# A change to a kernel

A Trainium2 kernel in raw Bass. Each change is traced through the code before it is run; then its result is given, and at the end why.

## The inputs

From the reference program:

~~~python
D_MODEL = 1024
BATCH = 1
SEQ = 512
DEPTH = 1
CHUNK = 64
Q_BLOCK = 128
EPS = 1e-6
DN_HEADS = 8
DN_DK = 128
DN_DV = 128
DN_CONV = 4
MLA_HEADS = 8
MLA_NOPE = 128
MLA_ROPE = 64
MLA_DV = 128
MLA_KV_RANK = 256
ROPE_THETA = 10000.0
D_FF = 2816
FFN_CONV = 3
DN_QK = DN_HEADS * DN_DK
DN_V = DN_HEADS * DN_DV
MLA_QD = MLA_HEADS * (MLA_NOPE + MLA_ROPE)
MLA_VD = MLA_HEADS * MLA_DV
IN_SPLITS = (DN_QK, DN_QK, DN_V, DN_V, DN_HEADS, DN_HEADS, MLA_QD, MLA_KV_RANK, MLA_ROPE, D_MODEL, D_MODEL)
D_IN = DN_QK * 2 + DN_V * 2 + DN_HEADS * 2 + MLA_QD + MLA_KV_RANK + MLA_ROPE + 2 * D_MODEL
HEAD_DIM = 64
RWKV_HEADS = 8
RWKV_WIDTH = RWKV_HEADS * HEAD_DIM
ATT_HEADS = 8
ATT_WIDTH = ATT_HEADS * HEAD_DIM
IDX_HEADS = 8
IDX_DIM = 64
DECAY_RANK = 64
AAA_RANK = 64
GATE_RANK = 128
MAX_TOPK = 256
D_FF_2 = ((8 * D_MODEL // 3 + 255) // 256) * 256
NORM_EPS = 1e-6
LNX_EPS = 64e-5
RWKV_COLS = 3 * RWKV_WIDTH + DECAY_RANK + AAA_RANK + GATE_RANK
ATT_COLS = 3 * ATT_WIDTH
def setup_inputs(seed=0):
    out = dict(first_inputs(seed))
    for name, value in second_inputs(seed + 1).items():
        if name != "x":
            out[name + "_2"] = value
    return out
def setup_inputs(seed=0):
    import zlib
    import numpy as np
    out = dict(_drawn_inputs(seed))
    spreads = {}
    factors = {'norm1_w': 7.674,
     'dn_norm_w': 8.0,
     'mla_kv_norm_w': 8.0,
     'mla_w_uk': 2.77,
     'mla_q_norm_w': 8.0,
     'mla_k_norm_w': 8.0,
     'norm2_w': 18.355,
     'ffn_conv_b': 25.565,
     'w_decay_up_2': 70.848,
     'k_k_2': 200.0,
     'k_a_2': 12.707,
     'lnx_g_2': 200.0,
     'lnx_b_2': 200.0,
     'norm1_g_2': 5.786,
     'w0_2': 26.568,
     'r_k_2': 6.86,
     'w_o_att_2': 23.841,
     'norm2_g_2': 64.0}
    for name, (base, spread) in spreads.items():
        noise = np.random.default_rng([zlib.crc32(name.encode()), seed]).standard_normal(out[name].shape)
        drawn = base * np.exp(spread * noise) if base else spread * noise
        out[name] = __import__('jax').numpy.asarray(drawn.astype(out[name].dtype))
    for name, factor in factors.items():
        out[name] = (out[name] * factor).astype(out[name].dtype)
    return out
~~~

## The kernel

This version passes the check below. Parts that the changes do not touch are left out, as marked.

~~~python
from contextlib import ExitStack
from itertools import chain
import numpy as np
import concourse.bass as bass
from concourse import mybir
F32 = mybir.dt.float32
F32R = mybir.dt.float32r
I32 = mybir.dt.int32
ALU = mybir.AluOpType
ACT = mybir.ActivationFunctionType
AX_X = mybir.AxisListType.X
P = 128
S = 512
D = 1024
KD = D // P
# ... lines 16 to 27 left out
LOW = -3e38
PANEL = 2048
SLOTS = 3
# ... lines 31 to 34 left out
class Jobs:
    def __init__(self):
        self.bank_of, self.use_of, self.last = {}, {}, {}
        self.turns, self.uses = {}, [0] * 8
        self.steps, self.open = 0, []
        self.panels, self.release, self.part = {}, [], []
    def begin(self, key, banks):
        n = self.turns.get(banks, 0)
        self.turns[banks] = n + 1
        b = banks[n % len(banks)]
        self.bank_of[key], self.use_of[key] = b, self.uses[b]
        self.uses[b] += 1
        self.open.append(key)
    def end(self, key, part):
        if key is None:
            key = self.open.pop()
        elif key in self.open:
            self.open.remove(key)
        self.steps += 1
        self.last[key] = self.steps
        if part is not None:
            self.last[key + (part,)] = self.steps
    def panel(self, stage, i):
        if (stage, i) not in self.panels:
            self.panels[stage, i] = len(self.panels)
            self.release.append(0)
            self.part.append(0)
        return self.panels[stage, i]
class Counting:
    def wait_ge(self, *wanted):
        pass
# ... lines 66 to 115 left out
ALL_BANKS, CHAIN_BANKS, DENSE_BANKS = tuple(range(8)), tuple(range(6)), (6, 7)
# ... lines 117 to 133 left out
def build(nc, a):
    jobs = Jobs()
    last, panels, panel_release, panel_part = jobs.last, jobs.panels, jobs.release, jobs.part
# ... lines 137 to 140 left out
    with ExitStack() as ctx:
# ... lines 142 to 144 left out
        def sem(name):
            if name not in sems:
                sems[name] = ctx.enter_context(nc.semaphore(name))
            return sems[name]
        with nc.sbuf_tensor("xT", [P, KD, S], F32) as xT:
# ... lines 150 to 153 left out
        with nc.sbuf_tensor("raw", [P, SLOTS, PANEL], F32) as raw:
            pass
        WL = sb("WL", [P, SLOTS, PANEL], F32R)
        with nc.sbuf_tensor("ar", [P, 50, S], F32) as ar:
# ... lines 158 to 163 left out
        modT = sb("modT", [P, 48])
        amp = sb("amp", [P, 2, KD])
# ... lines 166 to 169 left out
        st = sb("st", [P, 64])
# ... lines 171 to 176 left out
        pe_done = sem("pe_done")
        bank_read = [sem(f"bank{b}_read") for b in range(8)]
        panel_in = [sem(f"panel_in{s}") for s in range(SLOTS)]
# ... lines 180 to 183 left out
        def pst(name, i=0):
            return ps[:, bank(name, i), :]
# ... lines 186 to 196 left out
        def filled(eng, name, i=0):
            ahead(eng, name, i)
            eng.wait_ge(pe_done, last[name, i])
        def read(name, i=0):
            return bank_read[bank(name, i)], use(name, i) + 1
        def emptied(eng, name, i=0):
            ahead(eng, name, i)
            eng.wait_ge(*read(name, i))
        def linker(eng, chain):
            n = [0]
            def link(ins, s=None, value=None):
                if s is None:
                    n[0] += 1
                    s, value = chain, n[0]
                ins.then_inc(s, 1)
                eng.wait_ge(s, value)
            return link
        def tile(i):
            if i == EXTRA:
                return extra[:]
            if i >= 50:
                return (wide[:, 0, :], trig[:, 0, :], trig[:, 1, :], wide[:, 3, :])[i - 50]
            return ar[:, i, :]
        def tileR(i):
            return arR[:, i, :]
        def parts_in(high, low):
            return lambda k: (tileR(high[k]), tileR(low[k]))
        def h_mix(k):
            return hH[:, k, :], xL[:, k, :]
        def h_ff(k):
            return hH[:, k, :], tileR(H_LOW + k)
# ... lines 228 to 264 left out
        def spare(i):
            part = ar[:, 48 + i, :] if i < 2 else wide[:, i - 2, :] if i < 6 else trig[:, i - 6, :]
            return part.rearrange("p (h c) -> p h c", c=P)
# ... lines 268 to 283 left out
        def tok(which, t, lo=0, n=8):
            return sm4[:, which, t, lo:lo + n]
        SQUARES, RW_SQUARES = (19, 48), (24, 24)
        RS_K, QR_SQUARE, KSQ = (15, 48, 51, 52), (10, 15, 48, EXTRA), (14, 49, 10, EXTRA)
        KRW_SWAP, QR_SWAP, INDEX_SWAP, AQ_SWAP, AK_SWAP = 14, 44, 7, 12, 35
        Q_LOG, Q_SCALE = 0, 1
        SPLIT_AT = {"ckv": 0, "o_dn": 2, "o_mla": 10, "mix": 18, "y_rw": 26, "o_dsa": 30, "merged": 34}
        def part_ready(which, name, k):
            return sem(f"operand_{which}"), SPLIT_AT[name] + k + 1
# ... lines 293 to 298 stand in the diff
            def begin(name, i=0, banks=ALL_BANKS):
                if counting:
                    jobs.begin((name, i), banks)
                if use(name, i):
                    pe.wait_ge(bank_read[bank(name, i)], use(name, i))
            def end(ins, job=None, part=None):
                if counting:
                    jobs.end(job, part)
                ins.then_inc(pe_done, 1)
            def done_with(stage, i):
                if counting:
                    n = panels[stage, i]
                    panel_release[n] = jobs.steps
                    panel_part[n] = panel_part[n] or jobs.steps
            def panel(stage, i=0, width=256):
                n = jobs.panel(stage, i)
                pe.wait_ge(panel_low, n + 1)
                return [x[:, n % SLOTS, :].rearrange("p (k c) -> p k c", c=width) for x in (WH, WL)]
            def product(out, lhs, rhs, first, final):
                mm(out, lhs[0], rhs[0], start=first, stop=False)
                mm(out, lhs[0], rhs[1], start=False, stop=False)
                return mm(out, lhs[1], rhs[0], start=False, stop=final)
            def project(stage, src, jobs, ready=None, kt=KD, per=2, i0=0, banks=ALL_BANKS):
                for i in range(i0, i0 + jobs):
                    w = panel(stage, i // per, PANEL // kt)
                    begin(stage, i, banks)
                    for k in range(kt):
                        if ready and i == 0:
                            pe.wait_ge(*ready(k))
                        ins = product(pst(stage, i), [x[:, k, (i % per) * P:(i % per + 1) * P] for x in w], src(k), k == 0, k == kt - 1)
                    end(ins)
                    done_with(stage, i // per)
# ... lines 331 to 333 left out
            def project_by_k(jobs, src, ready, kt=KD, per=2):
                ws = [panel(stage, i // per, PANEL // kt) for stage, i in jobs]
                for stage, i in jobs:
                    begin(stage, i)
                def weights(j, k):
                    c = slice((jobs[j][1] % per) * P, (jobs[j][1] % per + 1) * P)
                    return [x[:, k, c] for x in ws[j]]
                last_of = [None] * len(jobs)
                for k in range(kt + 1):
                    if k < kt:
                        pe.wait_ge(*ready("high", k))
                        for j, (stage, i) in enumerate(jobs):
                            high_products(pst(stage, i), weights(j, k), src(k), k == 0)
                    if k:
                        pe.wait_ge(*ready("low", k - 1))
                        for j, (stage, i) in enumerate(jobs):
                            last_of[j] = mm(pst(stage, i), weights(j, k - 1)[0], src(k - 1)[1], start=False, stop=(k == kt))
                for (stage, i), ins in zip(jobs, last_of):
                    end(ins, (stage, i))
                    done_with(stage, i // per)
            def woven(stage, src, count, i0=0):
                for i in range(i0, i0 + count):
                    w = panel(stage, i // 2)
                    begin(stage, i, DENSE_BANKS)
                    for k in range(KD):
                        ins = product(pst(stage, i), [x[:, k, (i % 2) * P:(i % 2 + 1) * P] for x in w], src(k), k == 0, k == KD - 1)
                        if k == KD - 1:
                            end(ins)
                            done_with(stage, i // 2)
# ... lines 363 to 369 left out
            def tokens(x, t):
                return [part[:, t * P:(t + 1) * P] for part in x]
            def column_sums(name, i, squares, waits=(), sel="ones", banks=ALL_BANKS):
                begin(name, i, banks)
                for k, sq in enumerate(squares):
                    if k < len(waits):
                        pe.wait_ge(*waits[k])
                    ins = mm(pst(name, i), sel[k] if isinstance(sel, list) else const(sel), sq,
                             start=(k == 0), stop=(k == len(squares) - 1))
                end(ins)
# ... lines 380 to 382 left out
            def attention(name, units, score, value, smt, ptt, dense):
                n = len(units)
                for u in range(n + 2):
# ... lines 386 to 399 left out
                            begin((name, "turn", i), banks=CHAIN_BANKS)
                            for kt in range(qt + 1):
                                c = slice(kt * P, (kt + 1) * P)
                                ins = turn(pst((name, "turn", i))[:, c], tile(smt[i % 4])[:, c], const("ident"))
                            end(ins)
                    if u >= 2:
                        p, qt = units[u - 2]
                        for j in range(2):
                            emptied(pe, (name, "turn", 2 * (u - 2) + j))
# ... lines 409 to 419 stand in the diff
                        w = panel("down" + sfx, 3 * p + s)
                        nk = min(8, NF - 8 * s)
                        if p == 0:
                            pe.wait_ge(sem("gated_low" + sfx), min(8 * s + 8, NF))
                        for m, i in enumerate(jobs):
                            if s == 0:
                                begin("down" + sfx, i)
                            for k in range(nk):
                                kk = 8 * s + k
                                g = (tileR(G_HIGH + kk), tileR(G_LOW + kk)) if kk < NG else (hH[:, kk - NG, :], tileR(G_REST + kk - NG))
                                ins = product(pst("down" + sfx, i), [x[:, k, m * P:(m + 1) * P] for x in w], g, kk == 0, kk == NF - 1)
                            end(ins, ("down" + sfx, i), s)
                            done_with("down" + sfx, 3 * p + s)
            def block_1():
                def ada_rows(i):
                    pe.wait_ge(ada_in[i], 16)
                    begin("ada_rows", i)
                    for k in range(KD):
                        q = slice(32 * (k % 4), 32 * (k % 4) + 32)
                        ins = mm(pst("ada_rows", i)[q, :], st[:, k:k + 1].to_broadcast([P, 32]), tile(ADA_BASE[i] + k), start=(k < 4), stop=(k >= 4))
                    end(ins)
                def ada_columns(i):
                    emptied(pe, "ada_rows", i)
                    begin("ada", i)
                    for m in range(4):
                        ins = mm(pst("ada", i)[:, m:m + 1], tile(29 + i)[:, m * P:(m + 1) * P], st[:, 61:62], start=True, stop=True)
# ... lines 446 to 452 left out
                def first_projections(j, lo, hi):
                    i = QKV_ORDER[j]
                    w = panel("qkv", i // 2)
# ... lines 456 to 458 left out
                    for k in range(lo, hi + 1):
                        if k < hi:
                            if j == 0:
                                pe.wait_ge(*norm_step("high", "rms1", k))
                            high_products(out, [x[:, k, c] for x in w], h_mix(k), k == 0)
                        if k > lo:
                            if j == 0:
                                pe.wait_ge(*norm_step("low", "rms1", k - 1))
                            ins = mm(out, w[0][:, k - 1, c], h_mix(k - 1)[1], start=False, stop=(k == KD))
                    if hi == KD:
                        end(ins, ("qkv", i))
                        done_with("qkv", i // 2)
# ... lines 471 to 473 left out
                column_sums("rms1", 0, [tile(i) for i in (0, 6, 7)],
                            [norm_step("added", "rms1"), norm_step("squares", "rms1", 6), norm_step("squares", "rms1", 7)],
# ... lines 476 to 491 left out
                def unit_sums(g):
                    for n in range(4 * g, 4 * g + 4):
                        column_sums("l2", n, [tile(24 + n % 4)], [(sem("l2_sq"), n + 1)], banks=ALL_BANKS if g < 2 else SUM_BANKS)
# ... lines 495 to 650 left out
                for h in range(H):
                    column_sums("onorm", h, [tile(24 + h % 4)], [(sem("onorm_sq"), h + 1)], banks=(6, 7, 0, 2, 1, 4, 5))
# ... lines 653 to 664 left out
                column_sums("kvn", 0, [tile(12), tile(13)], [(sem("kv_sq"), i + 1) for i in range(2)])
# ... lines 666 to 681 left out
                w = panel("ukv", 0, D)
                latent = parts_in(CKV_HIGH, [CKV, CKV + 1])
                pe.wait_ge(*part_ready("low", "ckv", 1))
                for h in range(H):
                    begin("uk", h)
                    for k in range(2):
                        ins = product(pst("uk", h), [x[:, k, h * P:(h + 1) * P] for x in w], latent(k), k == 0, k == 1)
                    end(ins)
                done_with("ukv", 0)
                narrow_turn("qss", ("qss", 0), tile(MV + 7), H)
                w = panel("ukv", 1, D)
                for i in range(8):
                    t, half = i // 2, i % 2
                    begin("mv", i)
                    for k in range(2):
                        ins = product(pst("mv", i), tokens(latent(k), t), [x[:, k, half * S:(half + 1) * S] for x in w], k == 0, k == 1)
                    end(ins)
                    if i == 7:
                        done_with("ukv", 1)
                    if i % 4 == 3:
                        for h in range(i - 3, i + 1):
                            column_sums("kss", h, [tile(KSQ[h % 4])], [(sem("k_sq"), h + 1)])
# ... lines 704 to 726 left out
                          chain(woven("gate_dn0", h_mix, 2, 2), woven("gate_mla0", h_mix, 4), woven("gate_dn1", h_mix, 2)))
                for fb in range(2):
                    if fb:
                        project("gate_dn1", h_mix, 2, i0=2)
                    project(f"y_dn{fb}", parts_in(O_DN_HIGH, range(V0, V0 + 8)), 4, lambda k: part_ready("low", "o_dn", k))
                    if fb:
                        project("gate_mla1", h_mix, 4)
                    project(f"y_mla{fb}", parts_in(O_MLA_HIGH, range(QN, QN + 8)), 4, lambda k: part_ready("low", "o_mla", k))
# ... lines 735 to 742 stand in the diff
            def block_2():
                pe.wait_ge(consts_in, 16)
                column_sums("rms3", 0, [tile(i) for i in (42, 48, 49)],
                            [norm_step("added", "rms3"), norm_step("squares", "rms3", 6), norm_step("squares", "rms3", 7)])
                project_by_k([("wag", 0), ("rkv", 4)], h_mix, lambda part, k: norm_step(part, "rms3", k))
                project("rkv", h_mix, 1, i0=5)
                pe.wait_ge(small2_in, 16)
                pe.wait_ge(sem("lora_act"), 1)
# ... lines 751 to 759 left out
                for p in range(4):
                    column_sums("kkn", p, [tile(KK_T[p])], [(sem("kk_sq"), p + 1)], sel="same64")
# ... lines 762 to 790 left out
                def bonus(p):
                    column_sums("bon", p, [tile(KK_T[p])], [(sem("bonus_in"), p + 1)], sel="same64", banks=CHAIN_BANKS)
# ... lines 793 to 960 left out
                for p in range(4):
                    column_sums("gvar", p, [tile(36 + p)], [(sem("gn_sq"), p + 1)], sel="same64")
# ... lines 963 to 1015 left out
        def _(sp):
# ... lines 1017 to 1020 left out
            def load_panel(stage, i, n):
                if n >= SLOTS:
                    sp.wait_ge(pe_done, panel_release[n - SLOTS])
                dst, src = raw[:, n % SLOTS, :], a["panels"][PANEL_AT[stage] + i]
                if (stage, i) in NARROW_PART:
                    name, w = NARROW_PART[stage, i]
                    dst, src = (x.rearrange("p (k c) -> p k c", k=KD) for x in (dst, src))
                    sp.dma_start(dst[:, :, 0:w], a[name]).then_inc(panel_in[n % SLOTS], 16)
                    dst, src = dst[:, :, w:], src[:, :, w:]
                sp.dma_start(dst, src).then_inc(panel_in[n % SLOTS], 16)
# ... lines 1031 to 1034 left out
            sp.dma_start(xT[:], a["xT"]).then_inc(x_in, 16)
# ... lines 1036 to 1043 left out
            for (stage, i), n in panels.items():
# ... lines 1045 to 1084 left out
                if (stage, i) == ("wo", 0):
                    sp.wait_ge(pe_done, last["gate_mla1", 3])
                    sp.dma_start(xT[:], a["xT"]).then_inc(x_in, 16)
                if (stage, i) == ("rkv", 2):
                    for i in range(0, KD, 2):
                        emptied(sp, "down", i)
                        emptied(sp, "down", i + 1)
                        sp.dma_start(a["out"][:, i:i + 2, :], xT[:, i:i + 2, :]).then_inc(sem(f"x_kept{i // 2}"), 16)
                    sp.wait_ge(pe_done, last["rms3", 0])
# ... lines 1094 to 1097 left out
                if (stage, i) == ("wout", 0):
                    for j in range(KD // 2):
                        sp.wait_ge(sem(f"x_kept{j}"), 16)
                    sp.wait_ge(pe_done, last["gate_b", 7])
                    sp.dma_start(xT[:], a["out"]).then_inc(sem("x3_in"), 16)
            for i in range(0, KD, 2):
                sp.wait_ge(sem("y_out"), i + 2)
                sp.dma_start(a["out"][:, i:i + 2, :], xT[:, i:i + 2, :]).then_inc(out_sent, 16)
# ... lines 1106 to 1110 left out
        def _(act):
# ... lines 1112 to 1114 left out
            def split(value):
                while highs[0] < len(panel_release):
# ... lines 1117 to 1120 left out
                    act.wait_ge(panel_in[n % SLOTS], 16 * panel_loads(n))
                    link(nc.scalar.copy(WH[:, n % SLOTS, :], raw[:, n % SLOTS, :]), panel_high, n + 1)
            def high(dst, src, done, value):
                link(nc.scalar.copy(dst, src), done, value)
            def high_input(name, shift=None, part=(0, KD), stage=None):
                for i in range(*part):
                    if stage and i == 2:
                        ahead(act, *stage)
                    act.wait_ge(*norm_step("scaled", name, i))
                    if shift is None:
                        high(hH[:, i, :], tile(T_OF[name] + i % 4), *norm_step("high", name, i))
                    else:
                        link(af(hH[:, i, :], tile(T_OF[name] + i % 4), ACT.Identity, bias=shift(i)), *norm_step("high", name, i))
            def high_gated(sfx, i):
                if i < NG:
                    emptied(act, "up" + sfx, 4 * (i // 2) + 2 + i % 2)
                    high(tileR(G_HIGH + i), tile(i % 4), sem("gated_high" + sfx), i + 1)
            def high_rest(sfx):
                for i in range(NG, NF):
# ... lines 1140 to 1142 left out
                    high(hH[:, i - NG, :], tile(G_REST + i - NG), sem("gated_high" + sfx), i + 1)
            def squares(name, base, k=KD):
                for i in range(k):
                    link(af(tile(base + i), xT[:, i, :], ACT.Square), *norm_step("squares", name, i))
            def norm_squares(job, name, base):
                for i in range(KD):
                    if i < KD - 1:
                        emptied(act, job, i)
                    else:
                        logarithm_next()
                        act.wait_ge(*read(job, i))
                    link(af(tile(base + i), xT[:, i, :], ACT.Square), *norm_step("squares", name, i))
            def rstd(job, i, tmp, out, scale, done, value, bias="eps", power_bias=0.0):
                if job[:3] == "rms":
                    act.wait_ge(pe_done, last[job, i])
# ... lines 1158 to 1161 left out
            def logarithm_next():
                nc.scalar.preload_act_table_set("natural_log_exp_and_others")
# ... lines 1164 to 1173 left out
            def attention(name, units, scale, smt, ptt, out, before, between):
                n = len(units)
                for u in range(n + 2):
                    before(u)
                    if u < n:
# ... lines 1179 to 1182 left out
                        for j in range(2):
                            i = 2 * (u % 2) + j
                            ins = af(tile(smt[i])[:, 0:w], tile(smt[i])[:, 0:w], ACT.Exp, bias=st[:, i:i + 1],
                                     scale=scale(p, qt, j), accum_out=st[:, 4 + i:5 + i])
# ... lines 1187 to 1202 left out
            def gelu(sfx):
                for p in range(11):
                    for i in (2 * p, 2 * p + 1):
                        emptied(act, "up" + sfx, 4 * p + i % 2)
                        link(af(tile(i % 4), tile(i % 4), ACT.Gelu), sem("gelu" + sfx), i + 1)
# ... lines 1208 to 1224 left out
            def block_1():
                act.wait_ge(cols_in, 32)
                link(af(st[:, 0:8], cT[:], ACT.Silu), sem("silu_c"), 1)
# ... lines 1228 to 1341 left out
                logarithm_next()
# ... lines 1343 to 1351 left out
                for i in range(2):
                    link(af(tile(12 + i), tile(CKV + i), ACT.Square), sem("kv_sq"), i + 1)
                for i in range(12):
# ... lines 1355 to 1361 left out
                    else:
                        link(af(tile(QR_SQUARE[i - H]), pst("mq", i), ACT.Square), sem("qr_sq"), i - H + 1)
# ... lines 1364 to 1368 left out
                    if i == 3:
                        logarithm_next()
                        rstd("kvn", 0, tile(14), tile(15), 1.0 / RANK, sem("kv_rstd"), 1)
                        for k in range(2):
                            act.wait_ge(sem("ckv"), k + 1)
                            high(tileR(CKV_HIGH[k]), tile(CKV + k), *part_ready("high", "ckv", k))
                act.wait_ge(sem("kr_w"), 1)
                link(af(krope[:], krope[:], ACT.Square), sem("kr_sq"), 1)
# ... lines 1377 to 1381 left out
                logarithm_next()
                filled(act, "qss_turn")
                turned = pst("qss_turn")[:, 0:NT * H].rearrange("p (t h) -> p t h", h=H)
                link(af(sm4[:, Q_LOG, :, 0:H], turned, ACT.Ln, bias=col("eps"), scale=1.0 / 192), *read("qss_turn"))
                link(af(sm4[:, Q_SCALE, :, 0:H], sm4[:, Q_LOG, :, 0:H], ACT.Exp, bias=st[:, 58:59], scale=-0.5), sem("q_scale"), 1)
# ... lines 1387 to 1396 left out
                def mla_between(u):
                    if u in (5, 9, 13, 17):
                        for h in (u // 2 - 2, u // 2 - 1):
                            high(tileR(O_DN_HIGH[h]), tile(V0 + h), *part_ready("high", "o_dn", h))
# ... lines 1401 to 1408 left out
                for j, (name, m) in enumerate(WOVEN_GATES):
                    if j == 2:
                        for h in range(H):
                            high(tileR(O_MLA_HIGH[h]), tile(QN + h), *part_ready("high", "o_mla", h))
                    link(af(tile(GATE[name][m]), tile(GATE[name][m]), ACT.Sigmoid), sem("gate_ready"), j + 1)
                for n, (name, m) in enumerate([("gate_dn1", 2), ("gate_dn1", 3)] + [("gate_mla1", m) for m in range(4)]):
                    filled(act, name, m)
                    act.wait_ge(sem("gate_used"), n + 1)
                    link(af(tile(GATE[name][m]), pst(name, m), ACT.Sigmoid), *read(name, m))
                for i in range(KD):
                    if i >= 4:
                        ahead(act, "y_mla1", i - 4)
                    act.wait_ge(sem("mix"), i + 1)
# ... lines 1422 to 1428 stand in the diff
            def block_2():
                norm_squares("down", "rms3", 42)
                ahead(act, "down", KD - 1)
                rstd("rms3", 0, tile(38), tile(39), 1.0 / D, *norm_step("rstd", "rms3"))
                high_input("rms3")
                def key_parts(p):
                    emptied(act, "rkv", 4 + p)
                    link(af(tile(KK_T[p]), tile(KT + p), ACT.Square, scale=col("k_k", p)), sem("kk_sq"), p + 1)
                    link(nc.scalar.mul(tile(KAP + p), tile(KT + p), col("k_k", p)), sem("kap_scaled"), p + 1)
                def decays(p):
                    act.wait_ge(sem("g_cum"), p + 1)
                    gc = tile(40 + p)
                    link(af(tile(LD + p), tile(LD + p), ACT.Exp, scale=-RATE))
                    link(af(tile(EGC_T[p]), gc, ACT.Exp, scale=-RATE))
                    link(af(sm2[:, EC + 8 * p:EC + 8 * p + 8], gc[:, 63:S:64], ACT.Exp, scale=-RATE))
                    link(af(gc, gc, ACT.Exp, scale=RATE), sem("decays"), p + 1)
# ... lines 1445 to 1459 left out
                logarithm_next()
# ... lines 1461 to 1466 left out
                for p in range(4):
                    act.wait_ge(pe_done, last["kkn", p])
                    link(af(pst("kkn", p), pst("kkn", p), ACT.Ln, bias=st[:, 60:61], scale=float(2 ** 20)))
                    link(af(pst("kkn", p), pst("kkn", p), ACT.Exp, scale=-0.5, bias=col("ln1024")), sem("kk_rstd"), p + 1)
# ... lines 1471 to 1541 left out
                for p in range(4):
                    emptied(act, "gmean", p)
                    link(af(tile(36 + p), tile(RHO + p), ACT.Square), sem("gn_sq"), p + 1)
                logarithm_next()
                rstds("gvar", range(4), (40, 41, 42, 43), 1.0 / 64, sem("gn_rstd"), bias="lnx")
                for p in range(4):
# ... lines 1548 to 1550 left out
                    high(tileR(Y_HIGH[p]), tile(RHO + p), *part_ready("high", "y_rw", p))
# ... lines 1552 to 1578 left out
                def dsa_between(u):
                    if u in (5, 9, 13, 17):
                        p = u // 4 - 1
                        high(tileR(OA_HIGH[p]), tile(OA + p), *part_ready("high", "o_dsa", p))
# ... lines 1583 to 1591 left out
                for m in range(8):
                    ahead(act, "ya", m)
                    act.wait_ge(sem("merged"), m + 1)
                    high(tileR(MERGE_HIGH[m]), tile(MERGE + m), *part_ready("high", "merged", m))
                for i in range(KD):
                    if i < KD - 1:
                        emptied(act, "wout", i)
                    else:
                        logarithm_next()
                        act.wait_ge(*read("wout", i))
                    link(af(hH[:, i, :], xT[:, i, :], ACT.Identity, scale=col("norm2_2", i)), *norm_step("high", "rms4", i))
                    link(af(tile(i), xT[:, i, :], ACT.Square), *norm_step("squares", "rms4", i))
                ahead(act, "wout", 7)
                rstd("rms4", 0, tile(8), tile(RMS4_RSTD), 1.0 / D, *norm_step("rstd", "rms4"))
# ... lines 1606 to 1617 left out
                norm_squares("down_2", "rms5", 42)
                rstd("rms5", 0, tile(8), tile(9), 1.0 / D, *norm_step("rstd", "rms5"))
# ... lines 1620 to 1622 left out
        def _(dve):
            link = linker(dve, sem("dve_chain"))
            v = nc.vector
            tt, ts, stt = v.tensor_tensor, v.tensor_scalar, v.scalar_tensor_tensor
            def low(dst, src, high_part):
                return tt(dst, src, high_part.bitcast(F32), ALU.subtract)
            def low_part(name, k, t, base):
                dve.wait_ge(*part_ready("high", name, k))
                link(low(tileR(base + k), tile(base + k), tileR(t)), *part_ready("low", name, k))
            def lows(name, high_tiles, base):
                for k, t in enumerate(high_tiles):
                    low_part(name, k, t, base)
            def normed(name, rs, scale, shift, dst, kept=None, part=(0, KD)):
                dve.wait_ge(*norm_step("rstd", name))
                for i in range(part[0], part[1] + 2):
                    if i < part[1]:
                        link(stt(tile(T_OF[name] + i % 4), xT[:, i, :], scale(i), rs, ALU.mult, ALU.mult), *norm_step("scaled", name, i))
# ... lines 1640 to 1645 stand in the diff
                        if shift is None:
                            link(low(dst(j), t, h), *norm_step("low", name, j))
                        else:
                            link(stt(dst(j), t, shift(j), h.bitcast(F32), ALU.add, ALU.subtract), *norm_step("low", name, j))
            def causal_conv(job, i, out, taps, done, value, bias=None, tapped=None):
                src = pst(job, i)
                n = len(taps)
                if tapped:
                    dve.wait_ge(*tapped)
                else:
                    link(ts(out, src, taps[-1], bias, ALU.mult, ALU.add if bias is not None else ALU.bypass))
                for j in range(1, n):
                    ins = stt(out[:, j:S], src[:, 0:S - j], taps[n - 1 - j], out[:, j:S], ALU.mult, ALU.add)
# ... lines 1659 to 1662 left out
            def unit_inverses(low, temporary, squares, blocks_job, gathered):
                lower, unit = ar[:, low:low + 2, :], ps[:, DENSE_BANKS[0]:DENSE_BANKS[1] + 1, :]
                low3, unit3 = rows32(lower), rows32(unit)
                dve.wait_ge(sem(gathered), NT)
                for b in range(2):
                    link(v.transpose(low3[:, 16 * b:16 * b + 16, :], squares_by_column(squares[0], b)))
                for b in range(2):
                    filled(dve, blocks_job, b)
                    link(ts(unit[:, b, :], lower[:, b, :], -1.0, None, ALU.mult))
                link(v.memset(unit.rearrange("p a c -> p (a c)")[:, 0:1024:33], 1.0))
                yield
                for k in range(1, 31):
                    n = 31 - k
                    product = tile(temporary)[:, 0:n * k].rearrange("p (i j) -> p i j", j=k)
                    link(tt(product, low3[:, k + 1:32, k:k + 1].to_broadcast([P, n, k]), unit3[:, k:k + 1, 0:k].to_broadcast([P, n, k]), ALU.mult))
                    link(tt(unit3[:, k + 1:32, 0:k], unit3[:, k + 1:32, 0:k], product, ALU.subtract))
                    yield
                for b in range(2):
                    link(v.transpose(squares_by_column(squares[1], b), unit3[:, 16 * b:16 * b + 16, :]), *read(blocks_job, b))
# ... lines 1682 to 1685 left out
            def attention(name, units, negated, smt, bias, between):
                n = len(units)
                for u in range(n + 1):
                    if u >= 1:
# ... lines 1690 to 1693 left out
                        link(v.reciprocal(st[:, 12 + i:14 + i], st[:, 4 + i:6 + i]))
                        for j in range(2):
                            r, x = st[:, 12 + i + j:13 + i + j], tile(smt[i + j])[:, 0:w]
                            if j == 0:
                                link(ts(x, x, r, None, ALU.mult))
                            else:
                                link(ts(x, x, r, None, ALU.mult), sem(f"{name}_probs"), u)
                    if u < n:
                        p, qt = units[u]
                        w = (qt + 1) * P
                        for j in range(2):
# ... lines 1705 to 1708 left out
                            link(v.tensor_tensor_reduce(out=tile(smt[i])[:, 0:w], in0=pst((name, "scores", 2 * u + j))[:, 0:w], in1=bias(qt),
                                                        scale=1.0, scalar=LOW, op0=ALU.add, op1=ALU.max,
                                                        accum_out=st[:, 8 + i:9 + i]), *read((name, "scores", 2 * u + j)))
                        i = 2 * (u % 2)
                        link(negated(st[:, i:i + 2], st[:, 8 + i:10 + i], p, qt), sem(f"{name}_peak"), u + 1)
                    between(u)
            def gated_up(sfx, conv):
                for p in range(11):
                    for j in range(2):
                        i, job = 2 * p + j, 4 * p + j
                        filled(dve, "up" + sfx, job)
                        if i >= 4:
                            dve.wait_ge(sem("gated_low" + sfx), min(i - 3, NG))
                        conv(job, i, tile(i % 4))
                    for j in range(2):
                        i, job = 2 * p + j, 4 * p + 2 + j
                        filled(dve, "up" + sfx, job)
                        dve.wait_ge(sem("gelu" + sfx), i + 1)
                        link(tt(tile(i % 4) if i < NG else tile(G_REST + i - NG), tile(i % 4), pst("up" + sfx, job), ALU.mult), *read("up" + sfx, job))
            def tell(s, value):
                link(v.memset(st[:, 63:64], 0.0), s, value)
            def rope(x, swapped, s, value):
                link(tt(tile(swapped), tile(swapped), trig[:, 1, :], ALU.mult))
                link(tt(tile(x), tile(x), trig[:, 0, :], ALU.mult))
                link(tt(tile(x), tile(x), tile(swapped), ALU.add), s, value)
            def block_1():
# ... lines 1735 to 1755 left out
                link(v.memset(st[96:97, 61:62], 1.0), sem("one_in_32"), 1)
                for half in range(2):
# ... lines 1758 to 1761 left out
                    normed("rms1", tile(24), lambda i: amp[:, 0, i:i + 1], lambda i: modT[:, i:i + 1], lambda i: xL[:, i, :],
                           part=(k.start, k.stop))
# ... lines 1764 to 1785 left out
                link(stt(sm4[:, G, :, 0:8], sm4[:, AB_X, :, 0:8], -1.0, bm(sm4[:, AB_R, 0, 8:16], NT), ALU.mult, ALU.mult), sem("g_ready"), 1)
# ... lines 1787 to 1790 left out
                link(tt(sm4[:, KDEC, :, 0:8], sm4[:, GC, :, 8:16], sm4[:, GCB, :, 0:8], ALU.subtract), sem("gc_dve"), 1)
# ... lines 1792 to 1883 left out
                for h in range(H):
                    dve.wait_ge(sem("o_rstd"), h + 1)
                    link(stt(tile(V0 + h), tile(V0 + h), col("dn_norm"), tile(28 + h % 4), ALU.mult, ALU.mult), sem("o_scaled"), h + 1)
# ... lines 1887 to 1902 left out
                for k in range(2):
                    link(stt(tile(CKV + k), tile(CKV + k), col("kv_norm", k), tile(15), ALU.mult, ALU.mult), sem("ckv"), k + 1)
                lows("ckv", CKV_HIGH, CKV)
                link(ts(tile(KRW), krope[:], col("kn_rope"), None, ALU.mult), sem("kr_w"), 1)
# ... lines 1907 to 1912 left out
                link(ts(tile(40), tile(40), col("inv_freq"), None, ALU.mult))
                for i in range(2):
                    dst = tile(41) if i == 0 else tile(42)
                    link(ts(tile(43), tile(40), 1.0 / (2 * np.pi), 0.25 * i, ALU.mult, ALU.add))
                    link(ts(tile(43), tile(43), 12582912.0, None, ALU.add))
                    link(ts(tile(43), tile(43), -12582912.0, None, ALU.add))
                    link(stt(dst, tile(43), -TURN[0], tile(40), ALU.mult, ALU.add))
                    link(stt(dst, tile(43), -TURN[1], dst, ALU.mult, ALU.add))
                    link(stt(dst, tile(43), -TURN[2], dst, ALU.mult, ALU.add))
                    if i:
                        link(ts(dst, dst, float(np.float32(np.pi / 2)), None, ALU.add))
                    link(ts(dst, dst, PI_IN, -PI_IN, ALU.min, ALU.max), sem("angle"), i + 1)
                ada_out(11)
                link(stt(amp[:, 1, :], modT[:, 32:40], 1.0, col("norm2", 0, 8), ALU.add, ALU.mult))
# ... lines 1927 to 1932 left out
                weights = st[:, 59:60]
                link(tt(weights, col("qn_nope"), col("kn_nope"), ALU.mult))
                dve.wait_ge(sem("kr_sq"), 1)
                for h in range(H):
                    dve.wait_ge(sem("nope_sq"), H + h + 1)
                    sq = tile(KSQ[h % 4])[0:64, :]
                    link(tt(sq, sq, krope[0:64, :], ALU.add), sem("k_sq"), h + 1)
                for h in range(H):
# ... lines 1941 to 1943 left out
                    link(stt(tile(KN + h), tile(KN + h), weights, rs, ALU.mult, ALU.mult))
# ... lines 1945 to 1949 left out
                def negated_by_query(out, top, p, qt):
                    return stt(out, top, -1.0, sm4[:, Q_SCALE, qt, 2 * p:2 * p + 2], ALU.mult, ALU.mult)
# ... lines 1952 to 1962 left out
                for fb in range(2):
# ... lines 1964 to 1968 left out
                    for m in range(4):
                        g = gate(f"gate_mla{fb}", m)
                        filled(dve, f"y_mla{fb}", m)
                        link(tt(g, g, pst(f"y_mla{fb}", m), ALU.mult), *read(f"y_mla{fb}", m))
                        link(tt(tile(MIX + 4 * fb + m), tile(MIX + 4 * fb + m), g, ALU.add), sem("mix"), 4 * fb + m + 1)
                        tell(sem("gate_used"), 8 * fb + 4 + m + 1)
                        if fb:
                            for k in (2 * m, 2 * m + 1):
                                low_part("mix", k, MIX_HIGH[k], MIX)
                dve.wait_ge(x_in, 32)
# ... lines 1979 to 1989 stand in the diff
                    link(stt(xT[:, i, :], pst("down", i), modT[:, 40 + i:41 + i], xT[:, i, :], ALU.mult, ALU.add), *read("down", i))
            def block_2():
                link(ts(sm2[:, OM_MU:OM_MU + 14], col("mu", 0, 14), -1.0, 1.0, ALU.mult, ALU.add))
                link(ts(sm2[:, OM_KA:OM_KA + 4], col("k_a", 0, 4), -1.0, 1.0, ALU.mult, ALU.add))
                normed("rms3", tile(39), lambda i: col("norm1_2", i), None, lambda i: xL[:, i, :], "x_kept")
                def mix(j):
                    i = RKV_ORDER[j]
                    job, n = ("rkv", i) if i < 12 else ("wag", 0) if i == 12 else ("gd", 1)
                    filled(dve, job, n)
                    causal_conv(job, n, tile(i), [col("mu", i), sm2[:, OM_MU + i:OM_MU + i + 1]], None, None)
                def factor(p):
                    emptied(dve, "aup", 3)
                    link(ts(tile(FACTOR[p]), tile(BT + p), col("k_a", p), sm2[:, OM_KA + p:OM_KA + p + 1], ALU.mult, ALU.add), sem("key_factor"), p + 1)
# ... lines 2003 to 2007 left out
                for p in range(4):
                    emptied(dve, "wup", p)
                    link(v.tensor_tensor_scan(tile(40 + p), wide[:, 3, :], tile(LD + p), 0.0, ALU.mult, ALU.add))
                    link(tt(tile(LD + p), tile(40 + p), tile(LD + p), ALU.subtract), sem("g_cum"), p + 1)
# ... lines 2012 to 2018 left out
                for p in range(4):
                    ahead(dve, "kkn", p)
                    dve.wait_ge(sem("kk_rstd"), p + 1)
                    link(stt(pst("kkn", p), pst("kkn", p), 1e12, tile(KAP + p), ALU.min, ALU.mult))
# ... lines 2023 to 2065 left out
                def inverted(t):
                    for hf in range(2):
                        filled(dve, ("rw_xt5", t, hf))
                        link(tt(pair(RW_AX + 2 * t, hf), heads4(("rw_xt5", t, hf)), pair(RW_AX + 2 * t, hf), ALU.subtract), *read(("rw_xt5", t, hf)))
# ... lines 2070 to 2125 left out
                for n, i in enumerate((4, 0, 1, 2, 3)):
# ... lines 2127 to 2131 left out
                    link(tt(tile(QI + i), tile(INDEX_SWAP + i), tile(INDEX_COS + i), ALU.add), sem("index_roped"), n + 1)
                for i in range(24):
# ... lines 2134 to 2137 left out
                    if h == 0:
                        link(ts(acc, tile(REL[i % 2])[:, 0:w], wt, None, ALU.mult), sem("index_used"), i + 1)
                    else:
                        link(stt(acc, tile(REL[i % 2])[:, 0:w], wt, acc, ALU.mult, ALU.add), sem("index_used"), i + 1)
# ... lines 2142 to 2167 left out
                def merged_low(k):
                    dve.wait_ge(*part_ready("high", "merged", k))
                    link(low(tileR(MERGE_LOW[k]), tile(MERGE + k), tileR(MERGE_HIGH[k])), *part_ready("low", "merged", k))
                for m in range(8):
# ... lines 2172 to 2174 left out
                    link(tt(tile(MERGE + m), tile(MERGE + m), tile(GB[m]), ALU.add), sem("merged"), m + 1)
# ... lines 2176 to 2179 left out
                def weighted_low(i):
                    dve.wait_ge(*norm_step("high", "rms4", i))
# ... lines 2182 to 2189 left out
                dve.wait_ge(*norm_step("rstd", "rms4"))
# ... lines 2191 to 2203 left out
                dve.wait_ge(*norm_step("rstd", "rms5"))
                for i in range(KD):
                    link(stt(xT[:, i, :], xT[:, i, :], col("normf", i), tile(9), ALU.mult, ALU.mult), sem("y_out"), i + 1)
# ... lines 2207 to 2209 left out
        def _(pool):
# ... lines 2211 to 2229 left out
            def add_squares(name, base, stage=None):
                for i in range(1, KD - 2):
                    if stage:
                        ahead(pool, stage, i)
                    pool.wait_ge(*norm_step("squares", name, i))
# ... lines 2235 to 2239 left out
            def low_gated(sfx):
                for i in range(NF):
                    ahead(pool, "up" + sfx, 43 if i >= NG else 4 * (i // 2) + 2 + i % 2)
                    pool.wait_ge(sem("gated_high" + sfx), i + 1)
                    if i < NG:
                        link(tt(tileR(G_LOW + i), tile(i % 4), tileR(G_HIGH + i).bitcast(F32), ALU.subtract), sem("gated_low" + sfx), i + 1)
                    else:
                        rest = G_REST + i - NG
                        link(tt(tileR(rest), tile(rest), hH[:, i - NG, :].bitcast(F32), ALU.subtract), sem("gated_low" + sfx), i + 1)
            def block_1():
# ... lines 2250 to 2252 left out
                pool.wait_ge(*norm_step("low", "rms1", HALF - 1))
                for n in range(16):
# ... lines 2255 to 2259 left out
                    if n >= 4:
                        pool.wait_ge(pe_done, last["l2", n - 4])
# ... lines 2262 to 2313 left out
                for i in range(2 * H):
# ... lines 2315 to 2325 left out
                    if i == H + 2:
                        pool.wait_ge(pe_done, last["qss", 0])
                    if i >= H + 4:
                        pool.wait_ge(pe_done, last["kss", i - H - 4])
# ... lines 2330 to 2376 left out
def _panels(w, width=256, size=PANEL):
# ... lines 2378 to 2380 left out
    for n in range(0, w.shape[1], width):
        for k in range(0, kt, per):
            part = w[k * P:min(kt, k + per) * P, n:n + width]
# ... lines 2384 to 2410 left out
def lay_out(i):
# ... lines 2412 to 2416 left out
    panels = []
# ... lines 2418 to 2459 left out
~~~

## The check

Each version is built for the chip and then run in the instruction-level simulator with its race detector on. The run must end, and the outputs must be finite and agree with the reference within bounds. A version can fail by a data race, a semaphore race, a deadlock, NaN or inf, wrong values, a read of memory that it has not written, or a refusal by the build. The simulator fills memory that was never written with NaN and refuses most reads of bytes that still belong to an earlier tile.

## Change 1, to the kernel above

~~~diff
--- before.py
+++ after.py
@@ -293,6 +293,9 @@
         def norm_step(what, name, i=0):
             n = int(name[3:]) - 1
             return sem(f"norm_{what}"), n + 1 if what in ("rstd", "added") else KD * n + i + 1
+        UP_HIGH, UP_LOW = 32, 42
+        def up_weighted(part, k):
+            return sem(f"up_weighted_{part}"), k + 1
         T_OF = {"rms1": 25, "rms2": 10, "rms3": 34, "rms4": 10}
         def tensor_program(pe, te, counting):
             mm, turn = te.matmul, te.transpose
@@ -409,11 +412,29 @@
                         begin((name, "values", u - 2), banks=CHAIN_BANKS)
                         end(value(pst((name, "values", u - 2)), p, qt, [tile(i) for i in ptt]))
             def feed_forward(sfx, norm):
-                project_by_k([("up" + sfx, 0), ("up" + sfx, 1)], h_ff, lambda part, k: norm_step(part, norm, k))
                 if sfx:
+                    project_by_k([("up" + sfx, 0), ("up" + sfx, 1)], h_ff, lambda part, k: norm_step(part, norm, k))
                     column_sums("rms4", 0, [tile(i) for i in (0, 6, 7)],
                                 [norm_step("added", "rms4"), norm_step("squares", "rms4", 6), norm_step("squares", "rms4", 7)])
-                project("up" + sfx, h_ff, 42, i0=2)
+                    project("up" + sfx, h_ff, 42, i0=2)
+                else:
+                    w = panel("up")
+                    begin("up")
+                    for k in range(KD):
+                        if k == 2:
+                            column_sums("rms2", 0, [tile(i) for i in (24, 30, 31)],
+                                        [norm_step("added", "rms2"), norm_step("squares", "rms2", 6), norm_step("squares", "rms2", 7)])
+                        pe.wait_ge(*up_weighted("low", k))
+                        ins = product(pst("up"), [x[:, k, 0:P] for x in w], (tileR(UP_HIGH + k), tileR(UP_LOW + k)), k == 0, k == KD - 1)
+                    end(ins)
+                    done_with("up", 0)
+                    begin("up_shift")
+                    whole = raw[:, panels["up", 0] % SLOTS, :].rearrange("p (k c) -> p k c", c=256)
+                    for k in range(KD):
+                        ins = mm(pst("up_shift")[:, 0:1], whole[:, k, 0:P], modT[:, 24 + k:25 + k], start=(k == 0), stop=(k == KD - 1))
+                    end(ins)
+                    project_by_k([("up", 1), ("up", 2)], h_ff, lambda part, k: norm_step(part, norm, k))
+                    project("up", h_ff, 41, i0=3)
                 for p in range(4):
                     jobs = (2 * p, 2 * p + 1)
                     for s in range(3):
@@ -735,8 +756,6 @@
                 mixed = parts_in(MIX_HIGH, range(MIX, MIX + 8))
                 project_by_k([("wo", 0), ("wo", 1)], mixed, lambda part, k: part_ready(part, "mix", k))
                 project("wo", mixed, 6, i0=2)
-                column_sums("rms2", 0, [tile(i) for i in (24, 30, 31)],
-                            [norm_step("added", "rms2"), norm_step("squares", "rms2", 6), norm_step("squares", "rms2", 7)])
                 feed_forward("", "rms2")
             def head64(x, h):
                 return x[64 * (h % 2):64 * (h % 2) + 64]
@@ -1422,7 +1441,14 @@
                     if i == 0:
                         filled(act, "y_dn1", 3)
                     high(tileR(MIX_HIGH[i]), tile(MIX + i), *part_ready("high", "mix", i))
-                norm_squares("wo", "rms2", 24)
+                for i in range(KD):
+                    if i < KD - 1:
+                        emptied(act, "wo", i)
+                    else:
+                        logarithm_next()
+                        act.wait_ge(*read("wo", i))
+                    link(af(tile(24 + i), xT[:, i, :], ACT.Square), *norm_step("squares", "rms2", i))
+                    link(af(tileR(UP_HIGH + i), xT[:, i, :], ACT.Identity, scale=amp[:, 1, i:i + 1]), *up_weighted("high", i))
                 rstd("rms2", 0, tile(8), tile(9), 1.0 / D, *norm_step("rstd", "rms2"))
                 high_input("rms2", lambda i: modT[:, 24 + i:25 + i], stage=("rms2", 0))
                 gelu("")
@@ -1640,6 +1666,8 @@
                     if i >= part[0] + 2:
                         j = i - 2
                         dve.wait_ge(*norm_step("high", name, j))
+                        if name == "rms2" and j == 0:
+                            dve.wait_ge(pe_done, last["up", 0])
                         if kept and j % 2 == 0:
                             dve.wait_ge(sem(f"{kept}{j // 2}"), 16)
                         t, h = tile(T_OF[name] + j % 4), hH[:, j, :]
@@ -1979,11 +2007,17 @@
                 for i in range(KD):
                     filled(dve, "wo", i)
                     link(stt(xT[:, i, :], pst("wo", i), modT[:, 16 + i:17 + i], xT[:, i, :], ALU.mult, ALU.add), *read("wo", i))
+                    dve.wait_ge(*up_weighted("high", i))
+                    link(stt(tileR(UP_LOW + i), xT[:, i, :], amp[:, 1, i:i + 1], tileR(UP_HIGH + i).bitcast(F32), ALU.mult, ALU.subtract),
+                         *up_weighted("low", i))
                 normed("rms2", tile(9), lambda i: amp[:, 1, i:i + 1], lambda i: modT[:, 24 + i:25 + i],
                        lambda i: tileR(H_LOW + i))
                 def conv(job, i, dst):
                     causal_conv("up", job, dst, [col("fconv", 3 * i + j) for j in range(3)], None, None, bias=col("fbias", i))
-                filled(dve, "rms2")
+                filled(dve, "up_shift")
+                link(v.tensor_copy(st[:, 62:63], pst("up_shift")[:, 0:1]), *read("up_shift"))
+                link(tt(pst("up"), pst("up"), tile(9), ALU.mult))
+                link(ts(pst("up"), pst("up"), st[:, 62:63], None, ALU.add))
                 gated_up("", conv)
                 for i in range(KD):
                     filled(dve, "down", i)
~~~

### Trace

1. Hunks in order.
 - `UP_HIGH, UP_LOW = 32, 42` and `up_weighted` add arena tiles 32..39 and 42..49 and two semaphores.
 - `feed_forward("")` computes `up` 0 from unnormalised `xT * amp`, with `rms2` sums issued at k == 2. An `up_shift` product reads `raw` against `modT[:, 24+k]`. Jobs 1, 2 then 3..43 follow the old path.
 - The old `rms2` sums before `feed_forward` go.
 - ACT's `norm_squares("wo", ...)` becomes an inline loop that also writes `UP_HIGH + i`.
 - `normed` gains a wait on `last["up", 0]`.
 - DVE writes `UP_LOW + i` after each `wo` residual, copies `up_shift` to `st[:, 62:63]`, and scales and shifts `pst("up")` in place. `filled(dve, "rms2")` becomes `filled(dve, "up_shift")`.

2. Job counting. `begin("up")` opens ("up", 0). At k == 2 `column_sums` opens ("rms2", 0), and its `end` pops the newest key, so `rms2` closes first. The later `end(ins)` pops ("up", 0). Jobs `up` 1 and 2 read panels 0 and 1, and `project("up", h_ff, 41, i0=3)` runs 3..43, making 44 jobs as before.

3. Banks. The eight `wo` jobs take one turn of `ALL_BANKS`; then `up`, `rms2`, `up_shift`, `up` 1 and `up` 2 take the next five. Each waits on the `bank_read` of the `wo` job eight turns earlier, which DVE increments in its residual loop. `up_shift` is read once with `*read("up_shift")`. The two in-place edits of `pst("up")` carry no bank increment, leaving that to the convolution's release, whose line is left out. The k == 2 interruption uses a different bank, so its start flag cannot clear the `up` group's bits.

4. Does PE wait on panel ("up", 0) while ACT waits on `rms2`? PE now takes the panel before the sums. The body of `split` is partly left out. In block 2, however, PE takes `("up_2", 0)` and runs two jobs before `rms4`, while ACT does `ahead(act, "wout", 7)` and then waits on `rms4`. That sequence can end only if `ahead` splits panels whose first use comes later. Here panel `up` 0 takes the slot of `wo` panel 1, released at `wo` 3; `emptied(act, "wo", i)` runs to i = 6, past that point. The exact left-out condition cannot be checked, but the printed sequence supports no cycle.

5. First trips of the weighted loop. i = 0: DVE updates `xT[:, 0]` and increments the bank; ACT meets `emptied(act, "wo", 0)`, squares, writes tile 32 and raises high to 1; DVE waits for 1, writes tile 42 and raises low to 1; PE issues k = 0. i = 3 repeats with value 4. i = 7: ACT waits on `*read("wo", 7)`, writes tile 39 and raises 8; DVE writes tile 49, within the arena of 50. PE's remaining `wo` jobs need neither semaphore, so no ring closes. The `added` signal needs squares only.

6. The new wait in `normed`. At j == 0 DVE waits for `up` 0. PE needs lows 1..8, all issued earlier on DVE, and the squares from ACT. `rstd` needs `rms2`, which precedes the end of `up` 0. It can be met. It protects the `UP` tiles if `H_LOW` covers them; the constants for `H_LOW`, `MIX` and `MIX_HIGH` are left out, so overlap with the `wo` operands cannot be excluded from the print.

7. Removed waits. `filled(dve, "rms2")` gives way to a later PE count, and the moved sums keep all three waits. ACT's loop keeps the squares and `logarithm_next()`; the added Identity precedes `rstd`. The Trainium skill's ScalarE page puts cheap functions such as identity in every table set, so nothing is lost there.

8. Operands. `tt(pst("up"), pst("up"), tile(9), ALU.mult)` has one PSUM input, allowed by the Trainium skill's PSUM page. The `up_shift` matmul has both operands in F32, output column 0, 128 rows. `modT` was written by DVE before the low signals that PE has met. Other uses of `st` column 62 are not printed.

9. What does `whole` hold? It is `raw[:, panels["up", 0] % SLOTS, :]`, read after `panel("up")` has waited on `panel_low`. The allocation is `with nc.sbuf_tensor("raw", [P, SLOTS, PANEL], F32) as raw: pass`, followed at once by `WL = sb("WL", [P, SLOTS, PANEL], F32R)`. The first tensor is released on leaving the context, and `WL` has the same 3 * 2048 * 4 = 24576 bytes per partition, so it takes the same address.

10. Is that aliasing real? `ar` uses the same `with` form and `arR` shows the habit: `low(tileR(base + k), tile(base + k), tileR(t))` subtracts in place, and `parts_in(MIX_HIGH, range(MIX, MIX + 8))` then reads `MIX` as the low part. SP also holds a reload of `raw` until `pe_done` reaches `panel_release[n - SLOTS]`, needed because PE reads those bytes as `WL`. So `raw` is whole only between the DMA and the low split.

11. Consequence. PE waits for `panel_low` n + 1, so the slot holds W minus its rounded high part. `up_shift` therefore computes W_low · shift, a small residue, where W · shift is needed. No race arises: `panel_low` orders the write before the read, and the second `done_with("up", 0)` at `up` 1 moves the release past `up_shift`. The bytes are finite and written.

12. Effect. The convolution input for the first 128 channels becomes rstd * W(x * amp) with almost none of its W · shift. The other channels still get the shift through `h_ff`. The error enters the gate, `down`, the residual and all of block 2. Its size against the unseen bound depends on the shift in `modT`; the high/low products throughout suggest a tight bound.

13. Weighing. The semaphore and bank counts close; left-out tile constants remain a lesser risk of a race. The certain fault on every schedule is that `raw` has already become `WL` when `whole` is read. The forecast is finite but wrong values, with some chance that 128 channels' lost shift stays inside the bound.

Verdict before the run: it gives wrong values (chance of passing: 14 in 100).

### Result

The version read memory that it had not written, or went out of bounds.

~~~text
RuntimeError: Attempt to read data for sbuf tensor raw (id: 10) accessed memory that's potentially conflicting with
  - WL (line 143, 
~~~

## Trying a fix

Steps 9 to 11 found it: `whole` reads `raw`, whose bytes now belong to `WL`, the conflicting tensor that the cut message names. The check refuses the read itself. The repair must supply the whole weight, which is the sum of both panel parts in `w`.

~~~diff
--- before.py
+++ after.py
@@ -430,7 +430,8 @@
                     done_with("up", 0)
                     begin("up_shift")
-                    whole = raw[:, panels["up", 0] % SLOTS, :].rearrange("p (k c) -> p k c", c=256)
                     for k in range(KD):
-                        ins = mm(pst("up_shift")[:, 0:1], whole[:, k, 0:P], modT[:, 24 + k:25 + k], start=(k == 0), stop=(k == KD - 1))
+                        for part, x in enumerate(w):
+                            ins = mm(pst("up_shift")[:, 0:1], x[:, k, 0:P].bitcast(F32), modT[:, 24 + k:25 + k],
+                                     start=(k == 0 and part == 0), stop=(k == KD - 1 and part == 1))
                     end(ins)
                     project_by_k([("up", 1), ("up", 2)], h_ff, lambda part, k: norm_step(part, norm, k))
~~~

The sixteen matmuls read live `WH` and `WL` bytes after the wait on `panel_low`, and the later release at `up` 1 keeps the slot. Their sum is W times the shift, in F32 on both operands, with one start and one stop. The job and bank counts stay. What remains open is tiles 32 to 49 against the `wo` operands, `st` column 62 and the left-out body of `ahead`, any of which may hide a second fault. Chance of passing: 66 in 100.

The patched version deadlocked.

~~~text
DeadlockException: Deadlock detected!
simulate(): machine quiescent with 12 timeline(s) still parked — deadlock:
  Core 0: PE waits for ACT, ACT waits for DVE, DVE waits for PE.
  Core 0: PE is stuck at I-6286 (EventSemaphore, just before kernel.py:792): bank6_read (Sem107) is 38 and must be >= 39. ACT I-12717 (TensorCopy, kernel.py:1539) would add 1, but comes 88 instructions after I-12571, where ACT is stuck; 36 more instructions would add to it.
  Core 0: ACT is stuck at I-12571 (TensorCopy, kernel.py:1233): rw_made (Sem224) is 0 and must be >= 1. DVE I-15937 (Memset, kernel.py:1758) would add 1, but comes 3 instructions after I-15932, where DVE is stuck; 3 more instructions would add to it.
  Core 0: DVE is stuck at I-15932 (TensorTensor, kernel.py:2063): pe_done (Sem100) is 450 and must be >= 451. PE I-6293 (Matmult, kernel.py:792) woul
~~~

### A second try, on top of the first

The first fault is gone: the run passes the shift product and now shows a deadlock that the refused read had hidden. PE at line 792 waits for `bank6_read` to go from 38 to 39, which ACT would add 88 instructions past its wait for `rw_made`. DVE would add that after its wait for `pe_done` 451, and PE, the last writer named before the cut, is held at 450. The order depends on which banks the jobs hold. `begin` picks `banks[n % len(banks)]` from a count kept per tuple. The change adds one job, `begin("up_shift")`, to `ALL_BANKS`, so `up` 1 and every later job of that tuple moves one bank on, while the `CHAIN_BANKS` and `DENSE_BANKS` jobs stay. A repair can keep that count. Naming the bank of `rms2` in a tuple of its own does so; taking a turn of `DENSE_BANKS` would swap its two banks.

~~~diff
--- before.py
+++ after.py
@@ -429,5 +429,5 @@
                     end(ins)
                     done_with("up", 0)
-                    begin("up_shift")
+                    begin("up_shift", banks=(bank("rms2", 0),))
                     for k in range(KD):
                         for part, x in enumerate(w):
~~~

From `up` 1 on, each `ALL_BANKS` job regains the bank it had in the passing kernel, so block 2 gets its old order back. `up_shift` waits for the `rms2` sums to be read, likely by ACT's `rstd`, which needs nothing further from PE. DVE's copy then frees the bank for the later `up` job. The open risks are a race over left-out tile constants or `st` column 62, and rounding in the unnormalised first product. Chance of passing: 77 in 100.

The patched version passed the check.

The check's pass confirms both repairs: `up_shift` no longer reads through `raw`, and with the old bank turns block 2 ends. The jobs of block 2 that hold bank 6 stand in left-out lines; the shift of the turns is printed, and the pass with the old turns ties it to the deadlock. The patch cures both faults. It adds one ordering: PE, being in order, now holds `up_shift` and the jobs behind it until the `rms2` bank is read. `up` 1, the next job, had to wait for ACT's `rstd` anyway, since its high parts come after it. That ACT's `rstd` is that reader rests on left-out lines. The patched version was not run on a chip.

## Why change 1 failed

Two rules decide the case. The first comes from the check's description: most reads of bytes that still belong to an earlier tile are refused. After `panel_low` the slot belongs to `WL`. Before the change the printed read of `raw`, ACT's copy in `split`, followed `panel_in`, and PE read only the two parts.

A chip would be harmed too (not run): by the printed names and waits, those bytes hold the low residue, so the shift term would be nearly lost.

The second rule comes from `begin`: a job waits until the earlier use of its bank has been read, and PE issues in order. A bank is therefore safe only if neither that read nor anything its engine must finish first waits, directly or through another engine, for a later PE job. The fixed tuples of block 2 meet the `ALL_BANKS` jobs in an order that the old turn count made safe. Before the change the jobs after `wo` were `rms2`, `up` 0, `up` 1; moving `rms2` behind `up` 0 swaps two turns and leaves the rest, while `up_shift` added one.

The trace in hindsight. Steps 9 to 11 reached the faulty read, but step 11 closed it as "The bytes are finite and written" and step 13 ranked it as "finite but wrong values". That treated ownership as if only the stored values mattered. The check's text was enough to expect a refusal at the first `up_shift` matmul, so the size of the shift, weighed in step 12, was beside the point for this check.

Step 3 listed `up_shift` among the next five jobs of `ALL_BANKS` but did not compare that list with the old one. The old kernel took four turns up to `up` 2, so the extra turn carried on into block 2. Step 13's "The semaphore and bank counts close" was therefore not enough: the order of the waits was followed only for the jobs traced. The first try's forecast left this out as well.

Step 6 left a possible overlap of the `UP` tiles open. Those lines are unchanged in the patched version, so the check met no such fault there.

To carry over. When a change reads a buffer through an older name whose allocation has been closed, find which name last wrote those bytes at that point. Ordered and finite bytes can still be refused as another tile's data before any value is compared. When a change adds a job to a shared rotation, follow the shifted banks through every later job, too, far from the edited lines.
